# How the projection stage saves its first normalised tile to DRAM: staging buffer, issuing queue, and the waits around both

A Trainium2 kernel in raw Bass, reviewed for correctness before it was run.

## The reference

~~~python
import jax, jax.numpy as jnp
from jax import lax
import numpy as np
D_MODEL = 1024
BATCH = 1
SEQ = 2048
DEPTH = 1
GRID_W = 64
CTX_LEN = 256
MLA_HEADS = 8
MLA_Q_RANK = 256
MLA_KV_RANK = 128
MLA_NOPE = 64
MLA_ROPE = 32
MLA_V = 64
RET_HEADS = 8
RET_DK = 64
RET_DV = 64
RET_CHUNK = 128
N_EXPERTS = 16
EC_CAPACITY = 2
D_EXPERT = 768
Q_BLOCK = 128
ROPE_BASE = 10000.0
EPS = 1e-6
MIX_WIDTH = MLA_HEADS * MLA_V + RET_HEADS * RET_DV
IN_SIZES = (MLA_Q_RANK, MLA_KV_RANK, MLA_ROPE, RET_HEADS * RET_DK, RET_HEADS * RET_DK, RET_HEADS * RET_DV, RET_HEADS * RET_DV)
IN_SPLITS = tuple(int(s) for s in np.cumsum(IN_SIZES)[:-1])
D_IN = int(sum(IN_SIZES))
kernel_name = 'hybrid_mla_retention_ec_dit'
def rmsnorm(x, g):
    xf = x.astype(jnp.float32)
    y = xf * lax.rsqrt(jnp.mean(xf * xf, axis=-1, keepdims=True) + EPS)
    return (y * g.astype(jnp.float32)).astype(x.dtype)
def rope_2d(x, row, col):
    d = x.shape[-1]
    nf = d // 4
    inv = ROPE_BASE ** (-jnp.arange(nf, dtype=jnp.float32) / nf)
    ang = jnp.concatenate([row[:, None] * inv, col[:, None] * inv], axis=-1)
    cos = jnp.cos(ang)[None, :, None, :].astype(x.dtype)
    sin = jnp.sin(ang)[None, :, None, :].astype(x.dtype)
    x1, x2 = x[..., : d // 2], x[..., d // 2:]
    return jnp.concatenate([x1 * cos - x2 * sin, x1 * sin + x2 * cos], axis=-1)
def mla_qkv(cq, ckv, kr, g_q, g_kv, w_uq, w_ukv, row, col):
    B, L, _ = cq.shape
    q = (rmsnorm(cq, g_q) @ w_uq).reshape(B, L, MLA_HEADS, MLA_NOPE + MLA_ROPE)
    kv = (rmsnorm(ckv, g_kv) @ w_ukv).reshape(B, L, MLA_HEADS, MLA_NOPE + MLA_V)
    q_nope, q_rope = q[..., :MLA_NOPE], q[..., MLA_NOPE:]
    k_nope, v = kv[..., :MLA_NOPE], kv[..., MLA_NOPE:]
    k_rope = kr[:, :, None, :]
    if row is not None:
        q_rope = rope_2d(q_rope, row, col)
        k_rope = rope_2d(k_rope, row, col)
    k_rope = jnp.broadcast_to(k_rope, (B, L, MLA_HEADS, MLA_ROPE))
    return (jnp.concatenate([q_nope, q_rope], axis=-1),
            jnp.concatenate([k_nope, k_rope], axis=-1), v)
def block_attention(q, k, v):
    B, L, H, dk = q.shape
    nb = L // Q_BLOCK
    scale = dk ** -0.5
    qb = q.reshape(B, nb, Q_BLOCK, H, dk).transpose(1, 0, 2, 3, 4)
    def one_block(qblk):
        s = jnp.einsum('bqhd,bkhd->bhqk', qblk, k).astype(jnp.float32) * scale
        p = jax.nn.softmax(s, axis=-1).astype(v.dtype)
        return jnp.einsum('bhqk,bkhd->bqhd', p, v)
    out = lax.map(one_block, qb)
    return out.transpose(1, 0, 2, 3, 4).reshape(B, L, H, v.shape[-1])
def retention_qkv(rq, rk, rv, row, col):
    B, L, _ = rq.shape
    q = rq.reshape(B, L, RET_HEADS, RET_DK)
    k = rk.reshape(B, L, RET_HEADS, RET_DK) * (RET_DK ** -0.5)
    v = rv.reshape(B, L, RET_HEADS, RET_DV)
    if row is not None:
        q = rope_2d(q, row, col)
        k = rope_2d(k, row, col)
    return q, k, v
def retention_chunks(q, k, v, log_gamma, r0, inclusive):
    B, L, H, dk = q.shape
    dv = v.shape[-1]
    C = RET_CHUNK
    nc = L // C
    dt = q.dtype
    idx = jnp.arange(C, dtype=jnp.float32)
    diff = idx[:, None] - idx[None, :]
    mask = (diff >= 0) if inclusive else (diff > 0)
    decay_in = jnp.where(mask[None], jnp.exp(log_gamma[:, None, None] * jnp.maximum(diff, 0.0)[None]), 0.0)
    xi = jnp.exp(log_gamma[None, :] * (idx[:, None] + 1.0))
    zeta = jnp.exp(log_gamma[None, :] * (C - 1.0 - idx)[:, None])
    decay_chunk = jnp.exp(log_gamma * C)[None, :, None, None]
    qc = q.reshape(B, nc, C, H, dk)
    kc = k.reshape(B, nc, C, H, dk)
    vc = v.reshape(B, nc, C, H, dv)
    s = jnp.einsum('bnihd,bnjhd->bnhij', qc, kc) * decay_in.astype(dt)
    y_inner = jnp.einsum('bnhij,bnjhe->bnihe', s, vc)
    u = jnp.einsum('bnjhd,bnjhe->bnhde', kc * zeta[:, :, None].astype(dt), vc).astype(jnp.float32)
    def step(r, u_c):
        return decay_chunk * r + u_c, r
    r_fin, r_prev = lax.scan(step, r0, u.transpose(1, 0, 2, 3, 4))
    r_prev = r_prev.transpose(1, 0, 2, 3, 4).astype(dt)
    y_cross = jnp.einsum('bnihd,bnhde->bnihe', qc * xi[:, :, None].astype(dt), r_prev)
    return (y_inner + y_cross).reshape(B, L, H, dv), r_fin
def bidirectional_retention(q, k, v, qc, kc, vc, lg_f, lg_b):
    B = q.shape[0]
    r0 = jnp.zeros((B, RET_HEADS, RET_DK, RET_DV), jnp.float32)
    flip = lambda t: t[:, ::-1]
    yc_f, rc_f = retention_chunks(qc, kc, vc, lg_f, r0, True)
    y_f, _ = retention_chunks(q, k, v, lg_f, rc_f, True)
    yc_b, rc_b = retention_chunks(flip(qc), flip(kc), flip(vc), lg_b, r0, False)
    y_b, _ = retention_chunks(flip(q), flip(k), flip(v), lg_b, rc_b, False)
    return y_f + flip(y_b), yc_f + flip(yc_b)
def retention_out(y, gate, g_ret):
    B, L, H, dv = y.shape
    yf = y.astype(jnp.float32)
    mu = jnp.mean(yf, axis=-1, keepdims=True)
    var = jnp.mean(jnp.square(yf - mu), axis=-1, keepdims=True)
    yn = ((yf - mu) * lax.rsqrt(var + EPS)).reshape(B, L, H * dv) * g_ret.astype(jnp.float32)
    return yn.astype(y.dtype) * jax.nn.silu(gate)
def hybrid_mixer(h, hc, row, col, w_in, g_q, g_kv, w_uq, w_ukv, exp_f, exp_b, g_ret, w_o, want_ctx):
    B, S, _ = h.shape
    Lc = hc.shape[1]
    cq, ckv, kr, rq, rk, rv, rg = jnp.split(h @ w_in, IN_SPLITS, axis=-1)
    cq_c, ckv_c, kr_c, rq_c, rk_c, rv_c, rg_c = jnp.split(hc @ w_in, IN_SPLITS, axis=-1)
    q_a, k_a, v_a = mla_qkv(cq, ckv, kr, g_q, g_kv, w_uq, w_ukv, row, col)
    q_ac, k_ac, v_ac = mla_qkv(cq_c, ckv_c, kr_c, g_q, g_kv, w_uq, w_ukv, None, None)
    o_att = block_attention(q_a, jnp.concatenate([k_a, k_ac], axis=1), jnp.concatenate([v_a, v_ac], axis=1))
    lg_f = jnp.log1p(-jnp.exp2(-exp_f.astype(jnp.float32)))
    lg_b = jnp.log1p(-jnp.exp2(-exp_b.astype(jnp.float32)))
    q_r, k_r, v_r = retention_qkv(rq, rk, rv, row, col)
    q_rc, k_rc, v_rc = retention_qkv(rq_c, rk_c, rv_c, None, None)
    y_r, y_rc = bidirectional_retention(q_r, k_r, v_r, q_rc, k_rc, v_rc, lg_f, lg_b)
    y_lat = jnp.concatenate([o_att.reshape(B, S, MLA_HEADS * MLA_V), retention_out(y_r, rg, g_ret)], axis=-1) @ w_o
    if not want_ctx:
        return y_lat, None
    o_att_c = block_attention(q_ac, k_ac, v_ac)
    y_ctx = jnp.concatenate([o_att_c.reshape(B, Lc, MLA_HEADS * MLA_V), retention_out(y_rc, rg_c, g_ret)], axis=-1) @ w_o
    return y_lat, y_ctx
def expert_choice_ffn(h, w_router, w_gate, w_up, w_down):
    B, L, D = h.shape
    cap = EC_CAPACITY * L // N_EXPERTS
    aff = jax.nn.softmax((h @ w_router).astype(jnp.float32), axis=-1)
    g, idx = lax.top_k(jnp.swapaxes(aff, 1, 2), cap)
    xs = jax.vmap(lambda hb, ib: hb[ib])(h, idx)
    a = jnp.einsum('becd,edf->becf', xs, w_gate)
    u = jnp.einsum('becd,edf->becf', xs, w_up)
    y = jnp.einsum('becf,efd->becd', jax.nn.silu(a) * u, w_down) * g[..., None].astype(h.dtype)
    return jax.vmap(lambda ib, yb: jnp.zeros((L, D), yb.dtype).at[ib.reshape(-1)].add(yb.reshape(-1, D)))(idx, y)
def setup_inputs(seed: int = 0) -> dict:
    key = jax.random.key(seed)
    ks = jax.random.split(key, 24)
    f32 = jnp.float32
    def nrm(k, shape, scale):
        return jax.random.normal(k, shape, f32) * scale
    def gain(k, shape):
        return 1.0 + 0.05 * jax.random.normal(k, shape, f32)
    L = DEPTH
    head_exp = 5.0 + jnp.arange(RET_HEADS, dtype=f32)
    return {
        'x': nrm(ks[0], (BATCH, SEQ, D_MODEL), 1.0),
        'c': nrm(ks[1], (BATCH, D_MODEL), 1.0),
        'ctx': nrm(ks[2], (BATCH, CTX_LEN, D_MODEL), 1.0),
        'c_ctx': nrm(ks[3], (D_MODEL,), 1.0),
        'w_ada': nrm(ks[4], (L, D_MODEL, 6 * D_MODEL), 0.5 * D_MODEL ** -0.5),
        'b_ada': nrm(ks[5], (L, 6 * D_MODEL), 0.02),
        'g_norm_mix': gain(ks[6], (L, D_MODEL)),
        'g_norm_ffn': gain(ks[7], (L, D_MODEL)),
        'w_in': nrm(ks[8], (L, D_MODEL, D_IN), D_MODEL ** -0.5),
        'g_q_lora': gain(ks[9], (L, MLA_Q_RANK)),
        'g_kv_lora': gain(ks[10], (L, MLA_KV_RANK)),
        'w_uq': nrm(ks[11], (L, MLA_Q_RANK, MLA_HEADS * (MLA_NOPE + MLA_ROPE)), MLA_Q_RANK ** -0.5),
        'w_ukv': nrm(ks[12], (L, MLA_KV_RANK, MLA_HEADS * (MLA_NOPE + MLA_V)), MLA_KV_RANK ** -0.5),
        'ret_exp_fwd': head_exp + 0.1 * jax.random.normal(ks[13], (L, RET_HEADS), f32),
        'ret_exp_bwd': head_exp + 0.1 * jax.random.normal(ks[14], (L, RET_HEADS), f32),
        'g_ret': gain(ks[15], (L, RET_HEADS * RET_DV)),
        'w_o': nrm(ks[16], (L, MIX_WIDTH, D_MODEL), MIX_WIDTH ** -0.5),
        'w_router': nrm(ks[17], (L, D_MODEL, N_EXPERTS), D_MODEL ** -0.5),
        'w_exp_gate': nrm(ks[18], (L, N_EXPERTS, D_MODEL, D_EXPERT), D_MODEL ** -0.5),
        'w_exp_up': nrm(ks[19], (L, N_EXPERTS, D_MODEL, D_EXPERT), D_MODEL ** -0.5),
        'w_exp_down': nrm(ks[20], (L, N_EXPERTS, D_EXPERT, D_MODEL), D_EXPERT ** -0.5),
        'g_final': gain(ks[21], (D_MODEL,)),
    }
def reference(x, c, ctx, c_ctx, w_ada, b_ada, g_norm_mix, g_norm_ffn, w_in, g_q_lora, g_kv_lora, w_uq, w_ukv, ret_exp_fwd, ret_exp_bwd, g_ret, w_o, w_router, w_exp_gate, w_exp_up, w_exp_down, g_final):
    S = x.shape[1]
    rows = S // GRID_W
    row = jnp.repeat(jnp.arange(rows, dtype=jnp.float32), GRID_W)
    col = jnp.tile(jnp.arange(GRID_W, dtype=jnp.float32), rows)
    for layer in range(DEPTH):
        last = layer == DEPTH - 1
        mod = jax.nn.silu(c) @ w_ada[layer] + b_ada[layer]
        sh1, sc1, ga1, sh2, sc2, ga2 = (m[:, None, :] for m in jnp.split(mod, 6, axis=-1))
        mod_c = jax.nn.silu(c_ctx) @ w_ada[layer] + b_ada[layer]
        csh1, csc1, cga1, csh2, csc2, cga2 = jnp.split(mod_c, 6)
        h = rmsnorm(x, g_norm_mix[layer]) * (1.0 + sc1) + sh1
        hc = rmsnorm(ctx, g_norm_mix[layer]) * (1.0 + csc1) + csh1
        y, yc = hybrid_mixer(h, hc, row, col, w_in[layer], g_q_lora[layer], g_kv_lora[layer], w_uq[layer], w_ukv[layer], ret_exp_fwd[layer], ret_exp_bwd[layer], g_ret[layer], w_o[layer], not last)
        x = x + ga1 * y
        h = rmsnorm(x, g_norm_ffn[layer]) * (1.0 + sc2) + sh2
        x = x + ga2 * expert_choice_ffn(h, w_router[layer], w_exp_gate[layer], w_exp_up[layer], w_exp_down[layer])
        if not last:
            ctx = ctx + cga1 * yc
            hc = rmsnorm(ctx, g_norm_ffn[layer]) * (1.0 + csc2) + csh2
            ctx = ctx + cga2 * expert_choice_ffn(hc, w_router[layer], w_exp_gate[layer], w_exp_up[layer], w_exp_down[layer])
    return rmsnorm(x, g_final)
_drawn_inputs = setup_inputs
def setup_inputs(seed=0):
    import zlib
    import numpy as np
    out = dict(_drawn_inputs(seed))
    spreads = {}
    factors = {'b_ada': 2.959,
     'g_norm_mix': 3.78,
     'g_norm_ffn': 4.962,
     'g_q_lora': 8.0,
     'g_kv_lora': 8.0,
     'w_uq': 3.123,
     'g_ret': 7.226}
    for name, (base, spread) in spreads.items():
        noise = np.random.default_rng([zlib.crc32(name.encode()), seed]).standard_normal(out[name].shape)
        drawn = base * np.exp(spread * noise) if base else spread * noise
        out[name] = __import__('jax').numpy.asarray(drawn.astype(out[name].dtype))
    for name, factor in factors.items():
        out[name] = (out[name] * factor).astype(out[name].dtype)
    return out
~~~

## The kernel before

This version passed the check below.

Parts that the change does not touch are left out, as marked.

~~~python
import concourse.bass as bass
from concourse import mybir
from contextlib import ExitStack, contextmanager
F32 = mybir.dt.float32
U32 = mybir.dt.uint32
ALU = mybir.AluOpType
ACT = mybir.ActivationFunctionType
AX = mybir.AxisListType
P = 128
D = 1024
KD = D // P
SEQ, CTX = 2048, 256
TC, TM = CTX // P, SEQ // P
T = TC + TM
TOK = T * P
H = 8
NOPE, ROPE, DV = 64, 32, 64
DQ = NOPE + ROPE
QR, KVR = 256, 128
LAT = QR + KVR + ROPE
RW = 512
IN_PARTS = (slice(0, LAT), slice(LAT, LAT + RW), slice(LAT + RW, LAT + 2 * RW))
GRID_W = 64
ROPE_BASE = 10000.0
EPS = 1e-6
E, CAP, FE = 16, 2 * SEQ // 16, 768
KF = FE // P
RK_SCALE = 64 ** -0.5
ATT_SCALE = float(DQ) ** -0.5
N_SHARED_ROWS = 48 + 8 + 8 + 2 + 1
ROW_BADA, ROW_GMIX, ROW_GFFN, ROW_GQ, ROW_GKV = 0, 48, 56, 64, 66
# ... lines 32 to 45 left out
class ParitySignal:
    def __init__(self, nc, ctx, name, n=1):
        self.n = n
        self.sems = [ctx.enter_context(nc.semaphore(f"{name}_{x}")) for x in ("even", "odd")]
    def wait(self, eng, turn, u):
        eng.wait_ge(self.sems[u], turn * (16 * self.n) + (2 - u) * 16 * self.n)
def signals(nc, ctx, stage, steps, dma=(), unprimed=()):
    return {n: Signal(ctx.enter_context(nc.semaphore(f"{stage}_{n}")), per, lead=0 if n in unprimed else 2,
# ... lines 54 to 72 left out
class Settled:
    def __init__(self, nc, ctx):
        self.sem = ctx.enter_context(nc.semaphore("waits_settled"))
    def __call__(self, eng):
        eng.sem_inc(self.sem, 1)
def split_tensor(nc, ctx, name, shape):
    F32R = mybir.dt.float32r
    parts = ctx.enter_context(nc.sbuf_tensor(name, shape, F32R))
# ... lines 81 to 86 left out
def stage_semaphores(nc):
    taken = []
    def sem(name):
        taken.append(nc.alloc_semaphore(name=name))
# ... lines 91 to 105 left out
        dst, src = w["in_whole"][:, 1, :, c], ins["w_in"][0].rearrange("(k p) n -> p k n", p=P)[:, :, c.start + at:c.stop + at]
    elif part == 3:
        dst, src = w["uq"][:, :, :], ins["w_uq"][0].rearrange("(k p) n -> p k n", p=P)
    else:
        ukv = ins["w_ukv"][0].rearrange("p (h c d) -> p h c d", h=H, c=2)
        dst, src = (w["k"], w["v"])[part - 4][:, :, :], ukv[:, :, part - 4, :]
    sp.dma_start(dst, src).then_inc(loaded[part + 1 if part < 3 else 0], 16)
def project(nc, ins, perm, scratch, weights, w_loaded, xt, rope, x_loaded, tables, sg, settled):
    with stage_semaphores(nc) as sem, ExitStack() as ctx:
        def sb(name, shape, dt=F32):
            return ctx.enter_context(nc.sbuf_tensor(name, shape, dt))
        w_in, w_uq, w_k, w_v = (weights[n] for n in ("in", "uq", "k", "v"))
        w_whole = weights["in_whole"]
        xn = sb("x_normed", [P, D])
        xst = sb("x_stats", [P, 2])
        za = sb("z_latent", [P, LAT])
        zst = sb("latent_stats", [P, 4])
        lat = sb("latent_normed", [P, 4 * P])
        krt = sb("kr_terms", [P, 2, ROPE])
        latT = sb("latent_T", [P, 3, P])
        krT = sb("kr_T", [ROPE, P])
        rterm = sb("ret_terms", [P, 2, RW])
        MW = 256
        MODS = 4 * D // MW
        mod_acc = sb("mod_sums", [P, MW])
        mod_bias = sb("mod_bias", [P, 2, MW])
        mod_row = sb("mod_row", [1, MW])
        sb("w_query_gate_room", [P, 2, KD, RW])
        perm["w_qg_at"] = nc.sbuf_base - KD * 2 * RW * 4
        w_qg = perm["w_qg"] = nc.alloc_sbuf_tensor_at("w_query_gate_whole", [P, 2, KD, RW], F32, offset=perm["w_qg_at"])
        mod_w = nc.alloc_sbuf_tensor_at("ada_rest", [P, 2, KD, MW], F32, offset=perm["w_qg_at"] + KD * RW * 4)
        hT, hT_whole = zip(*[split_tensor(nc, ctx, f"h_T{u}", [P, 2, KD, P]) for u in range(2)])
        q_sb = sb("q_rows", [P, H, DQ])
        qr = sb("q_rope_terms", [P, 2, H, ROPE])
        qT_sb = sb("qT_rows", [DQ, H, P])
        k_sb = sb("kT_rows", [P, 4, P])
        v_sb = sb("v_rows", [P, H * DV])
        cos_r, sin_r = rope[:, :, 0:64], rope[:, :, 64:128]
        cos_m, sin_m = rope[:, :, 128:128 + ROPE], rope[:, :, 128 + ROPE:]
        rk, rv = (sb(f"ret_{n}_rows", [P, RW]) for n in "kv")
        kz = sb("k_zeta", [P, H, 2, 64])
        st = [sb(f"chunk_state{u}", [P, RW]) for u in range(2)]
        banks = [ctx.enter_context(nc.psum_tensor(f"bank{b}", [P, 512], F32)) for b in range(8)]
        mod_loaded = ParitySignal(nc, ctx, "ada_rest_loaded", 2)
        zero_state = sem("zero_state")
        w_rounded = sem("w_in_rounded")
        w_rest = sem("w_in_rest")
        NCH = 4
        CW = 2 * D // NCH
        temps = [perm["w_qg_at"]]
        def temp(name, shape, dt=F32):
            n = 4
            for d in shape[1:]:
                n *= d
            n = (n + 31) // 32 * 32
            temps[0] += n
            return nc.alloc_sbuf_tensor_at(name, shape, dt, offset=temps[0] - n)
        wbuf = temp("ada_w", [P, NCH, KD, CW])
        crow = [temp(f"ada_column_rows{j}", [P, CW]) for j in range(2)]
        dist = temp("distances_sb", [P, 2, P])
        cs32 = temp("ada_csilu_padded", [P, KD, 32])
        rows = temp("shared_rows", [N_SHARED_ROWS, P])
        cin = temp("ada_c", [P, 2, KD])
        cexp = temp("ada_cexp", [P, 2, KD])
        one_of = temp("ada_part_sum", [P, 2])
        expo = temp("ret_expo", [P, 2 * H])
        tt = temp("decay_t", [P, 2 * H])
        acc = temp("decay_series", [P, 2 * H])
        small = temp("decay_small", [P, 2 * H])
        lnv = temp("decay_ln", [P, 2 * H])
        big = temp("decay_big", [P, 2 * H], U32)
        zin = temp("zeta_in", [P, 2 * H])
        xin_ = temp("xi_in", [P, 2 * H])
        posb = temp("positions_sb", [P, 6])
        assert temps[0] <= nc.sbuf_usable_end, temps[0]
        decm = perm["decay"]
        csilu = perm["csilu"]
        pcol, prow, psh = banks[0:2], banks[2:4], banks[4]
        s_c = sem("c_loaded")
        s_ident = sem("identity_loaded")
        s_rows = sem("shared_rows_loaded")
        s_small = sem("small_loaded")
        s_w = [sem(f"ada_loaded{j}") for j in range(NCH)]
        s_exp = sem("c_exp")
        s_silu = sem("c_silu")
        s_pad = sem("c_padded")
        s_sel = sem("part_sum_set")
        s_const = sem("constants_set")
        s_tr = sem("shared_transposed")
        s_cols = sem("shared_columns")
        s_ps = sem("ada_in_psum")
# ... lines 197 to 209 left out
                turn(t, t % 2, min(T - 1 - t, 2), True)
        @block.sync
        def _(sp):
            def load_x(row, u):
                sp.dma_start(xt[u][:, :], ins["x_all"][bass.ds(row, P), :]).then_inc(x_loaded.sems[u], 32)
            def load_tables(row, u):
                sp.dma_start(rope[:, u, :], ins["rope_tables"][bass.ds(row, P), :]).then_inc(tables.sems[u], 32)
            def store(t, ready, src, dst, stored):
                sg[ready].wait(sp, t)
                settled(sp)
                sp.dma_start(dst, src).then_inc(sg[stored].sem, 16)
            def load_query_gate(j):
                c = LAT + 3 * RW * j
                sp.dma_start(w_qg[:, j, :, :], ins["w_in"][0].rearrange("(k p) n -> p k n", p=P)[:, :, c:c + RW]).then_inc(perm["w_qg_loaded"][j], 16)
            def load_mod(col, u):
                c = bass.ds(col, MW)
                sp.dma_start(mod_w[:, u, :, :], ins["w_ada"][0].rearrange("(p k) n -> p k n", k=KD)[:, :, c]).then_inc(mod_loaded.sems[u], 32)
                sp.dma_start(mod_bias[0:1, u, :], ins["b_ada"][0:1, c]).then_inc(mod_loaded.sems[u], 32)
            def start_loads():
                w_ada = ins["w_ada"][0].rearrange("(p k) n -> p k n", k=KD)
                def load_ada(n):
                    sp.dma_start(wbuf[:, n], w_ada[:, :, n * CW:(n + 1) * CW]).then_inc(s_w[n], 16)
                sp.dma_start(cin[:, 0, :], ins["c"].rearrange("o (p k) -> (o p) k", k=KD)).then_inc(s_c, 16)
                sp.dma_start(cin[:, 1, :], ins["c_ctx"].rearrange("(p k) -> p k", k=KD)).then_inc(s_c, 16)
                load_ada(0)
                sp.dma_start(perm["ident"][:, :], ins["identity"]).then_inc(s_ident, 16)
                load_x(0, 0)
                for r0, k, src in ((ROW_BADA, 48, ins["b_ada"]), (ROW_GMIX, 8, ins["g_norm_mix"]),
                                   (ROW_GFFN, 8, ins["g_norm_ffn"]), (ROW_GQ, 2, ins["g_q_lora"]),
                                   (ROW_GKV, 1, ins["g_kv_lora"])):
                    sp.dma_start(rows[r0:r0 + k, :], src.rearrange("o (j p) -> (o j) p", p=P)).then_inc(s_rows, 16)
                sp.dma_start(expo[:, 0:H], ins["ret_exp_fwd"].partition_broadcast(P)).then_inc(s_small, 16)
                sp.dma_start(expo[:, H:], ins["ret_exp_bwd"].partition_broadcast(P)).then_inc(s_small, 16)
                sp.dma_start(posb[:, :], ins["positions"]).then_inc(s_small, 16)
                sp.dma_start(dist[:, :, :], ins["distances"]).then_inc(s_small, 16)
                load_ada(1)
                load_project_weights(sp, ins, weights, 0, w_loaded)
                for n in range(2, NCH):
                    load_ada(n)
                load_tables(0, 0)
                load_project_weights(sp, ins, weights, 1, w_loaded)
                load_x(P, 1)
                for part in range(2, 6):
                    load_project_weights(sp, ins, weights, part, w_loaded)
            start_loads()
            def turn(t, u, ahead, queries):
                t0 = t if isinstance(t, int) else None
                row = t * P
                at = bass.ds(row, P)
                if ahead == 2:
                    sg["x_normed"].wait(sp, t)
                    settled(sp)
                    load_x(row + 2 * P, u)
                if ahead:
                    for user in ("ret_k", "kr_lat"):
                        sg[user].wait(sp, t - 1)
                        settled(sp)
                    if queries:
                        sg["q_roped"].wait(sp, t - TC - 1)
                        settled(sp)
                    load_tables(row + P, 1 - u)
                if t0 == 1:
                    sp.wait_ge(zero_state, 2)
                    for w in range(2):
                        load_mod(2 * D + w * MW, w)
                    load_query_gate(0)
                if queries:
                    sg["mod_sums"].wait(sp, t - TC)
                    settled(sp)
                    if ahead == 2:
                        load_mod(t * MW + 2 * D, u)
                store(t, "ret_k", rk[:, :], scratch["rk"][at, :], "rk_stored")
                if ahead:
                    store(t + 1, "hT", hT_whole[1 - u][:, 1, :, :], scratch["h"][bass.ds(row + P, P)], "h_stored")
                store(t, "latT", krT[:, :], scratch["kT"][4, 0:ROPE, at], "kr_stored")
                store(t, "ret_v", rv[:, :], scratch["rv"][at, :], "rv_stored")
                if queries:
                    store(t - TC, "mod_row", mod_row[:, :], scratch["mod_rows"][0:1, bass.ds(t * MW - TC * MW, MW)], "mod_stored")
                if t0 == T - 1:
                    load_query_gate(1)
                store(t, "k_rows", k_sb[:, :, :], scratch["kT"][0:4, :, at].rearrange("a p n -> p a n"), "k_stored")
                store(t, "v_rows", v_sb[:, :], scratch["v"][at, :], "v_stored")
                if t0 == 0:
                    sp.wait_ge(zero_state, 1)
                sg["state"].wait(sp, t - 1)
                settled(sp)
                store(t, "u_back", st[u][:, :], scratch["state"][at, :], "state_stored")
                if queries:
                    store(t - TC, "qT_rows", qT_sb[:, :, :], scratch["qT"][:, :, at].rearrange("h d n -> d h n"), "q_stored")
            loop(sp, turn)
            for n in ("kr_stored", "k_stored", "v_stored", "rk_stored", "rv_stored", "h_stored", "state_stored"):
                sg[n].wait(sp, T - 1)
            sg["q_stored"].wait(sp, TM - 1)
# ... lines 303 to 316 left out
        def _(pe):
            def z(t, u, bank, lo, n):
                for k in range(KD):
                    for i, (hp, wp) in enumerate(((0, 0), (0, 1), (1, 0))):
                        m = pe.matmul(banks[bank][:, 0:n], hT[u][:, hp, k, :], w_in[:, wp, k, lo:lo + n],
                                      start=(k == 0 and i == 0), stop=(k == KD - 1 and i == 2))
                m.then_inc(sg["z_psum"].sem, 1)
            def turn(t, u, ahead, queries):
# ... lines 325 to 355 left out
                if queries:
                    for half in range(2):
                        if half and ahead:
                            sg["hT"].wait(pe, t + 1, 1)
                        for k in range(2):
                            m = pe.matmul(banks[4 + half][:, 0:384], latT[:, k, :], w_uq[:, k, half * 384:(half + 1) * 384],
                                          start=(k == 0), stop=(k == 1))
                        m.then_inc(sg["q_psum"].sem, 1)
                if ahead:
                    sg["hT"].wait(pe, t + 1, 3)
                for j in range(4):
                    m = pe.matmul(banks[6][:, j * P:(j + 1) * P], w_k[:, 2 * j:2 * j + 2, :].rearrange("p h d -> p (h d)"),
# ... lines 368 to 377 left out
                for h in range(H):
                    m = pe.matmul(banks[4][:, h * 64:(h + 1) * 64], kz[:, h, :, :].rearrange("p w d -> p (w d)"),
                                  rv[:, h * 64:(h + 1) * 64], start=True, stop=True)
                m.then_inc(sg["u_psum"].sem, 1)
# ... lines 382 to 416 left out
        def _(act):
# ... lines 418 to 442 left out
            def round_h(t, u):
                sg["z_psum"].wait(act, t - 2)
                for g in range(2):
                    k = slice(4 * g, 4 * g + 4)
                    sg["hT"].wait(act, t, 2 * g + 2)
                    act.activation(hT[u][:, 0, k, :], hT_whole[u][:, 1, k, :], ACT.Copy).then_inc(sg["h_rounded"].sem, 1)
            def turn(t, u, ahead, queries):
                if ahead:
# ... lines 451 to 455 left out
                sg["latT_psum"].wait(act, t - 1)
                act.activation(lat[:, 0:QR], za[:, 0:QR], ACT.Square, accum_out=zst[:, 0:1]).then_inc(sg["lat_rstd"].sem, 1)
                act.activation(lat[:, QR:QR + KVR], za[:, QR:QR + KVR], ACT.Square, accum_out=zst[:, 1:2]).then_inc(sg["lat_rstd"].sem, 1)
                sg["lat_rstd"].wait(act, t, 2)
                act.activation(zst[:, 2:3], zst[:, 0:1], ACT.Ln, bias=perm["eps"][:, :], scale=1.0 / QR).then_inc(sg["lat_rstd"].sem, 1)
                act.activation(zst[:, 3:4], zst[:, 1:2], ACT.Ln, bias=perm["eps"][:, :], scale=1.0 / KVR).then_inc(sg["lat_rstd"].sem, 1)
                sg["lat_rstd"].wait(act, t, 4)
                act.activation(zst[:, 2:4], zst[:, 2:4], ACT.Exp, scale=-0.5).then_inc(sg["lat_rstd"].sem, 1)
                if queries:
                    sg["mod_psum"].wait(act, t - TC)
                    sg["mod_stored"].wait(act, t - TC - 1)
                    act.activation(mod_row[:, :], banks[7][0:1, 0:MW], ACT.Copy).then_inc(sg["mod_row"].sem, 1)
                if ahead:
                    round_h(t + 1, 1 - u)
                sg["z_psum"].wait(act, t, 3)
                sg["rv_stored"].wait(act, t - 1)
                sg["u_psum"].wait(act, t - 1)
                act.activation(rv[:, :], banks[3][:, :], ACT.Copy).then_inc(sg["ret_v"].sem, 1)
                if queries:
                    sg["qT_psum"].wait(act, t - TC - 1)
                    for g in range(2):
                        sg["q_psum"].wait(act, t - TC, g + 1)
                        act.activation(q_sb[:, 4 * g:4 * g + 4, :].rearrange("p h d -> p (h d)"), banks[4 + g][:, 0:384], ACT.Copy).then_inc(sg["q_rows"].sem, 1)
                sg["k_psum"].wait(act, t)
                sg["k_stored"].wait(act, t - 1)
                act.activation(k_sb[:, :, :].rearrange("p a n -> p (a n)"), banks[6][:, :], ACT.Copy).then_inc(sg["k_rows"].sem, 1)
                sg["v_psum"].wait(act, t)
                sg["v_stored"].wait(act, t - 1)
                act.activation(v_sb[:, :], banks[7][:, :], ACT.Copy).then_inc(sg["v_rows"].sem, 1)
                sg["u_psum"].wait(act, t)
                sg["state_stored"].wait(act, t - 1)
                act.activation(st[u][64:128, :], banks[4][64:128, :], ACT.Copy).then_inc(sg["u_back"].sem, 1)
                if queries:
                    sg["q_stored"].wait(act, t - TC - 1)
                    for g in range(2):
                        sg["qT_psum"].wait(act, t - TC, g + 1)
                        act.activation(qT_sb[:, 4 * g:4 * g + 4, :].rearrange("p h n -> p (h n)"), banks[5 + 2 * g][0:DQ, :], ACT.Copy).then_inc(sg["qT_rows"].sem, 1)
            def round_w(part):
                act.wait_ge(w_loaded[1 + part], 16)
                act.activation(w_in[:, 0, :, IN_PARTS[part]], w_whole[:, 1, :, IN_PARTS[part]], ACT.Copy).then_inc(w_rounded, 1)
            act.wait_ge(s_const, 2)
            x_stats(0, 0)
            decay()
            round_w(0)
            round_h(0, 0)
            sg["hT"].wait(act, 0)
            act.dma_start(scratch["h"][0:P], hT_whole[0][:, 1, :, :]).then_inc(sg["h_stored"].sem, 16)
            for part in (1, 2):
                round_w(part)
            loop(act, turn)
        @block.gpsimd
        def _(pool):
            def turn(t, u, ahead, queries):
                sg["ret_k"].wait(pool, t)
                sg["u_psum"].wait(pool, t - 1)
                for w in range(2):
                    pool.tensor_tensor(kz[:, :, w, :], halves(rk[:, :]), last(perm["zeta"][:, w * H:(w + 1) * H], 64), ALU.mult).then_inc(sg["k_zeta"].sem, 1)
                if not queries:
                    return
                n = t - TC
                tables.wait(pool, t, u)
                sg["q_rows"].wait(pool, n)
                x = q_sb[:, :, NOPE:]
                pool.tensor_tensor(qr[:, 0, :, :], x, mid(cos_m[:, u, :], H), ALU.mult).then_inc(sg["q_roped"].sem, 1)
                for half in range(2):
                    o = slice(half * 16, half * 16 + 16)
                    s = slice(NOPE + 16 - half * 16, NOPE + 32 - half * 16)
                    pool.tensor_tensor(qr[:, 1, :, o], q_sb[:, :, s], mid(sin_m[:, u, o], H), ALU.mult).then_inc(sg["q_roped"].sem, 1)
                sg["q_roped"].wait(pool, n, 3)
                pool.tensor_tensor(x, qr[:, 0, :, :], qr[:, 1, :, :], ALU.add).then_inc(sg["q_roped"].sem, 1)
            loop(pool, turn)
        @block.vector
        def _(dve):
            def x_norm(t, u):
                sg["x_rstd"].wait(dve, t)
                sg["xT_psum"].wait(dve, t - 1)
                dve.tensor_scalar(xn[:, :], xt[u][:, :], xst[:, 1:2], None, ALU.mult).then_inc(sg["x_normed"].sem, 1)
            def modulate(t, u):
                sg["z_psum"].wait(dve, t - 2)
                for g in range(2):
                    o = hT_whole[u][:, 1, 4 * g:4 * g + 4, :]
                    sg["xT_psum"].wait(dve, t, g + 1)
                    sc = perm["tile_scale"][:, bass.ds(t, 1), 4 * g:4 * g + 4].rearrange("p o k -> p (o k)")
                    sh = perm["tile_shift"][:, bass.ds(t, 1), 4 * g:4 * g + 4].rearrange("p o k -> p (o k)")
                    dve.tensor_tensor(o, banks[5 + g][:, :].rearrange("p (k n) -> p k n", k=4), last(sc, P), ALU.mult).then_inc(sg["hT"].sem, 1)
                    sg["hT"].wait(dve, t, 2 * g + 1)
                    dve.tensor_tensor(o, o, last(sh, P), ALU.add).then_inc(sg["hT"].sem, 1)
            def rest(t, u):
                sg["h_stored"].wait(dve, t)
                for g in range(2):
                    k = slice(4 * g, 4 * g + 4)
                    sg["h_rounded"].wait(dve, t, g + 1)
                    dve.tensor_tensor(hT[u][:, 1, k, :], hT_whole[u][:, 1, k, :], hT[u][:, 0, k, :].bitcast(F32), ALU.subtract).then_inc(sg["h_rest"].sem, 1)
            def rope_ret(t, u, bank, dst, scale, sig, stored):
                src = halves(banks[bank][:, :])
                a, b = (halves(rterm[:, j, :]) for j in range(2))
                dve.scalar_tensor_tensor(a, src, scale, mid(cos_r[:, u, :], H), ALU.mult, ALU.mult).then_inc(sig.sem, 1)
                for half in range(2):
                    o = slice(half * 32, half * 32 + 32)
                    s = slice(32 - half * 32, 64 - half * 32)
                    dve.scalar_tensor_tensor(b[:, :, o], src[:, :, s], scale, mid(sin_r[:, u, o], H), ALU.mult, ALU.mult).then_inc(sig.sem, 1)
                sig.wait(dve, t, 3)
                stored.wait(dve, t - 1)
                dve.tensor_tensor(dst, rterm[:, 0, :], rterm[:, 1, :], ALU.add).then_inc(sig.sem, 1)
            def modulation_sums(w, u):
                mod_loaded.wait(dve, w, u)
                sg["mod_psum"].wait(dve, w - 1)
                for k in range(KD):
                    if k:
                        sg["mod_sums"].wait(dve, w, k)
                    dve.scalar_tensor_tensor(mod_acc[:, :], mod_w[:, u, k, :], perm["csilu"][:, k, 0:1], mod_acc[:, :] if k else mod_bias[:, u, :],
                                             ALU.mult, ALU.add).then_inc(sg["mod_sums"].sem, 1)
            def advance_state(t, u):
                sg["state"].wait(dve, t - 1)
                sg["u_back"].wait(dve, t)
                after = st[1 - u][0:64, :]
                dve.tensor_tensor(halves(after), halves(st[u][0:64, :]), last(perm["dchunk"][0:64, :], 64), ALU.mult).then_inc(sg["state"].sem, 1)
                sg["state"].wait(dve, t, 1)
                dve.tensor_tensor(after, after, banks[4][0:64, :], ALU.add).then_inc(sg["state"].sem, 1)
            def turn(t, u, ahead, queries):
                if ahead:
                    x_norm(t + 1, 1 - u)
                if not (isinstance(t, int) and t == 0):
                    advance_state(t - 1, 1 - u)
                if queries:
                    modulation_sums(t - TC, u)
                tables.wait(dve, t, u)
                sg["lat_rstd"].wait(dve, t)
                sg["latT_psum"].wait(dve, t - 1)
                kr, c, s = za[:, QR + KVR:], cos_m[:, u, :], sin_m[:, u, :]
                sig = sg["kr_lat"]
                dve.tensor_scalar(lat[:, 0:QR], za[:, 0:QR], zst[:, 2:3], None, ALU.mult).then_inc(sig.sem, 1)
                dve.tensor_scalar(lat[:, QR:QR + KVR], za[:, QR:QR + KVR], zst[:, 3:4], None, ALU.mult).then_inc(sig.sem, 1)
                dve.tensor_tensor(krt[:, 0, :], kr, c, ALU.mult).then_inc(sig.sem, 1)
                dve.tensor_tensor(krt[:, 1, 0:16], kr[:, 16:32], s[:, 0:16], ALU.mult).then_inc(sig.sem, 1)
                dve.tensor_tensor(krt[:, 1, 16:32], kr[:, 0:16], s[:, 16:32], ALU.mult).then_inc(sig.sem, 1)
                sig.wait(dve, t, 5)
# ... lines 593 to 698 left out
def retention(nc, ins, perm, scratch, sg, once, settled):
    with ExitStack() as ctx:
        def sb(name, shape, dt=F32):
            return ctx.enter_context(nc.sbuf_tensor(name, shape, dt))
# ... lines 703 to 705 left out
        w_whole = perm["w_qg"]
        hT, hT_whole = zip(*[split_tensor(nc, ctx, f"chunk_h_T{u}", [P, 2, KD, P]) for u in range(2)])
        rope = sb("chunk_rope_rows", [P, 2, 2 * 64 + 2 * ROPE])
        cos_r, sin_r = rope[:, :, 0:64], rope[:, :, 64:128]
# ... lines 710 to 730 left out
        banks = [ctx.enter_context(nc.psum_tensor(f"rbank{b}", [P, 512], F32)) for b in range(8)]
# ... lines 732 to 747 left out
        def _(sp):
            def load_h(row, u):
                sp.dma_start(hT_whole[u][:, 1, :, :], scratch["h"][bass.ds(row, P)]).then_inc(h_loaded.sems[u], 32)
                sp.dma_start(rope[:, u, :], ins["rope_tables"][bass.ds(row, P), :]).then_inc(h_loaded.sems[u], 32)
            def load_k(row, u):
# ... lines 753 to 815 left out
        def _(pe):
            def z(r, u, bank, part, first):
                for k in range(KD):
                    if first:
                        w_rest.wait(pe, 0, part * KD + k + 1)
                    for i, (hp, wp) in enumerate(((0, w_hi), (0, w_lo), (1, w_hi))):
                        m = pe.matmul(banks[bank][:, :], hT[u][:, hp, k, :], wp[:, part, k, :],
                                      start=(k == 0 and i == 0), stop=(k == KD - 1 and i == 2))
                m.then_inc(sg["z_psum"].sem, 1)
# ... lines 825 to 886 left out
        def _(act):
# ... lines 888 to 904 left out
            def round_h(r, u):
                h_loaded.wait(act, r, u)
                sg["z_psum"].wait(act, r - 2)
                act.activation(hT[u][:, 0, :, :], hT_whole[u][:, 1, :, :], ACT.Copy).then_inc(sg["h_rounded"].sem, 1)
            def gate_exp(r):
                sg["z_psum"].wait(act, r, 2)
# ... lines 911 to 934 left out
        def _(dve):
# ... lines 936 to 939 left out
            def rest_h(r, u):
                sg["h_rounded"].wait(dve, r)
                dve.tensor_tensor(hT[u][:, 1, :, :], hT_whole[u][:, 1, :, :], hT[u][:, 0, :, :].bitcast(F32), ALU.subtract).then_inc(sg["h_rest"].sem, 1)
            def rope_q(r, u):
                sig = sg["ret_q"]
# ... lines 945 to 1024 left out
RETENTION_STEPS = {
# ... lines 1026 to 1030 left out
RETENTION_ONCE = {"power_set": ("mod_row", 1), "first_carry": ("mod_psum", 2), "w_rounded": ("h_rounded", 16), "w_rest": ("h_rest", 16)}
RETENTION_ONCE_DMAS = {"g_ret_loaded": "q_stored", "context_loaded": "state_stored"}
def attention(nc, perm, scratch, sg, settled):
    NB, QB = SEQ // 512, 512
    HB = QB // 2
    S_BANKS = (0, 1, 2, 7)
    BLOCKS = H * NB
    G = 3
    GROUPS = T // G
    PAIRS = T // 2
    HELD = 8
    PAIRS_LATER = [n for n in range(1, PAIRS - 1) if n != HELD // 2]
    with ExitStack() as ctx:
        def sb(name, shape, dt=F32):
            return ctx.enter_context(nc.sbuf_tensor(name, shape, dt))
# ... lines 1046 to 1054 left out
        held = ctx.enter_context(nc.psum_tensor("score_banks", [P, 2, QB], F32))
        low = [held[:, 0, :], held[:, 1, :], ctx.enter_context(nc.psum_tensor("abank2", [P, 512], F32))]
        mx_psum = ctx.enter_context(nc.psum_tensor("max_bank", [P, 2, QB], F32))
        banks = [*low, mx_psum[:, 0, :], mx_psum[:, 1, :],
                 *[ctx.enter_context(nc.psum_tensor(f"abank{b}", [P, 512], F32)) for b in range(5, 8)]]
        kq_loaded, v_loaded = ParitySignal(nc, ctx, "head_kq_loaded", 3), ParitySignal(nc, ctx, "head_v_loaded")
        ones_set = ctx.enter_context(nc.semaphore("ones_set"))
# ... lines 1062 to 1066 left out
        THIRD = TOK // 3
# ... lines 1068 to 1316 left out
ATTENTION_STEPS = {"rounded": 6, "rest": 6, "s_psum": 18, "scores": 18, "max_keys": 10, "max_T": 1, "max_rep": 1,
                   "max_psum": 1, "shifted": 6, "probs": 6, "out_psum": 1, "out_stored": 3}
ATTENTION_STEPS_AGAIN = {"summed": ("q_psum", 5), "valued": ("q_rows", 1), "raw": ("q_roped", 1)}
ATTENTION_DMAS = ("out_stored",)
def mix_out(nc, ins, perm, scratch, sg, w_loaded, settled):
    with ExitStack() as ctx:
        def sb(name, shape, dt=F32):
            return ctx.enter_context(nc.sbuf_tensor(name, shape, dt))
# ... lines 1325 to 1327 left out
        KH = KD // 2
# ... lines 1329 to 1339 left out
        sums_loaded = ctx.enter_context(nc.semaphore("att_sums_moved"))
# ... lines 1341 to 1343 left out
        banks = [ctx.enter_context(nc.psum_tensor(f"obank{b}", [P, 512], F32)) for b in range(7)]
        x_loaded, att_loaded = ParitySignal(nc, ctx, "x_again_loaded"), ParitySignal(nc, ctx, "att_tile_loaded")
        inv_loaded = ParitySignal(nc, ctx, "att_inverse_loaded", 2)
        r_loaded = ctx.enter_context(nc.semaphore("w_router_loaded"))
        power = sb("x2_minus_half", [P, 1])
        power_set = ctx.enter_context(nc.semaphore("x2_minus_half_set"))
        ffn_folded = ctx.enter_context(nc.semaphore("ffn_rows_folded"))
# ... lines 1351 to 1561 left out
MIX_OUT_STEPS = {"x2": 3, "x2_stored": 1, "x2_normed": 1, "xn_stored": 1, "y_psum": 2, "h2T": 2,
                 "x2T_psum": 2, "r_psum": 1, "router": 3, "router_exp": 1, "x2_rstd": 3}
MIX_OUT_STEPS_AGAIN = {"x2_scaled": ("x_normed", 1), "mix_rounded": ("k_rows", 2), "mix_rest": ("v_rows", 2), "w_o_rounded": ("k_zeta", 4), "w_o_rest": ("ret_v", 4), "att_scaled": ("ret_k", 1), "inverted": ("u_back", 1)}
MIX_OUT_DMAS = ("x2_stored", "xn_stored")
def experts(nc, ins, perm, scratch, out, sg, d_loaded, settled):
    Y_BANKS = (3, 4, 5, 2)
    BITS = 30
    with ExitStack() as ctx:
        def sb(name, shape, dt=F32):
            return ctx.enter_context(nc.sbuf_tensor(name, shape, dt))
        BF16 = mybir.dt.bfloat16
        F32R = mybir.dt.float32r
        M = TM
        FG = 4
        GC = 2 * P
        NG, ND = FE // GC, 2 * KF
        RING = 6
        gu_at = nc.sbuf_base
        w_gu, w_gu_whole = zip(*[split_tensor(nc, ctx, f"w_gate_up{c}", [P, 2, 2, KD, GC]) for c in range(NG)])
        HELD = 2 * 2 * KD * GC // D
        rows_in = [nc.alloc_sbuf_tensor_at(f"final_in{c}", [P, HELD, D], F32, offset=gu_at + c * HELD * D * 4) for c in range(M // HELD)]
        w_d, w_d_whole = zip(*[split_tensor(nc, ctx, f"w_down{i}", [P, 2, 512]) for i in range(RING)])
        HALF = M // 2
        SEG = P // E
        ROUNDS = BITS // 2
# ... lines 1587 to 1633 left out
        banks = [ctx.enter_context(nc.psum_tensor(f"ebank{b}", [P, 512], F32)) for b in range(8)]
        consts_loaded = ctx.enter_context(nc.semaphore("search_consts_loaded"))
        gu_loaded = [ctx.enter_context(nc.semaphore(f"w_gate_up_loaded{c}")) for c in range(NG)]
        picked = ctx.enter_context(nc.semaphore("pick_steps"))
        counted = ctx.enter_context(nc.semaphore("search_counted"))
        steps_set = ctx.enter_context(nc.semaphore("search_steps_set"))
        values_split = ctx.enter_context(nc.semaphore("token_values_split"))
        values_rest = ctx.enter_context(nc.semaphore("token_values_rest"))
        picked_pe = ctx.enter_context(nc.semaphore("pick_sums"))
        g_loaded = ctx.enter_context(nc.semaphore("g_final_loaded"))
        in_loaded = [ctx.enter_context(nc.semaphore(f"final_in_loaded{g}")) for g in range(M // FG)]
        squared = ctx.enter_context(nc.semaphore("final_squared"))
        rstd = ctx.enter_context(nc.semaphore("final_rstd"))
        normed = ctx.enter_context(nc.semaphore("final_normed"))
        stored = ctx.enter_context(nc.semaphore("final_stored"))
        own_gathered = ctx.enter_context(nc.semaphore("own_rows_gathered"))
        own_summed = ctx.enter_context(nc.semaphore("own_rows_summed"))
        own_squared = ctx.enter_context(nc.semaphore("own_rows_squared"))
        own_rstd = ctx.enter_context(nc.semaphore("own_rows_rstd"))
        own_normed = ctx.enter_context(nc.semaphore("own_rows_normed"))
        own_stored = ctx.enter_context(nc.semaphore("own_rows_stored"))
        block = ctx.enter_context(nc.Block())
        aff = perm["aff"]
        LAST = E - 1
# ... lines 1658 to 1780 left out
        def _(pe):
            PASSES = ((0, 0), (0, 1), (1, 0))
# ... lines 1783 to 2122 left out
EXPERT_STEPS = {"gu_psum": 6, "d_psum": 12, "slots": 4, "gathered": 2, "scattered": 2, "rows_added": 1, "y_rows": 4, "one_hot": 18,
                "slots_psum": 1, "xT_psum": 4, "gate_exp": 6, "hidden": 12}
EXPERT_STEPS_AGAIN = {"gu_rounded": ("x_rstd", 6), "gu_rest": ("xT_psum", 6),
                      "d_rounded": ("hT", 12), "d_rest": ("z_psum", 12),
                      "gathered_rounded": ("lat_rstd", 4), "gathered_rest": ("kr_lat", 4),
                      "hid_rounded": ("latT_psum", 6), "hid_rest": ("latT", 6)}
EXPERT_DMAS = ("gathered", "scattered")
PROJECT_STEPS = {
    "kr_stored": 1, "k_stored": 1, "v_stored": 1, "rk_stored": 1, "rv_stored": 1, "h_stored": 1, "state_stored": 1,
    "q_stored": 1,
    "x_rstd": 3, "x_normed": 1, "xT_psum": 2, "hT": 4, "h_rounded": 2, "h_rest": 2, "z_psum": 3, "z_latent": 1,
    "lat_rstd": 5, "kr_lat": 6, "latT_psum": 1, "latT": 4, "q_psum": 2, "q_rows": 2, "q_roped": 4, "qT_psum": 2,
    "qT_rows": 2, "k_psum": 1, "k_rows": 1, "v_psum": 1, "v_rows": 1, "ret_k": 4, "ret_v": 1, "k_zeta": 2,
    "u_psum": 1, "u_back": 1, "state": 2, "mod_sums": 8, "mod_psum": 1, "mod_row": 1, "mod_stored": 1,
}
PROJECT_DMAS = ("kr_stored", "k_stored", "v_stored", "rk_stored", "rv_stored", "h_stored", "state_stored", "q_stored", "mod_stored")
def program(nc, ins, out, stages=9, dbg=None):
    with ExitStack() as ctx:
        def sb(name, shape, dt=F32):
            return ctx.enter_context(nc.sbuf_tensor(name, shape, dt))
        def dram(name, shape):
            return nc.dram_tensor(name, shape, F32).ap()
# ... lines 2145 to 2176 left out
        perm["w_qg_loaded"] = [ctx.enter_context(nc.semaphore(f"w_{n}_loaded")) for n in ("query", "gate")]
# ... lines 2178 to 2180 left out
        with ExitStack() as mixer:
            def msb(name, shape):
                return mixer.enter_context(nc.sbuf_tensor(name, shape, F32))
# ... lines 2184 to 2189 left out
            with ExitStack() as projection:
                weights = {n: projection.enter_context(nc.sbuf_tensor(f"w_{n}_sb", shape, F32)) for n, shape in
                           (("uq", [P, 2, H * DQ]), ("k", [P, H, NOPE]), ("v", [P, H, DV]))}
                weights["in"], weights["in_whole"] = split_tensor(nc, projection, "w_in_sb", [P, 2, KD, LAT + 2 * RW])
                w_loaded = [projection.enter_context(nc.semaphore(f"proj_weights_loaded{n}")) for n in range(4)]
                xt = [projection.enter_context(nc.sbuf_tensor(f"x_tile{u}", [P, D], F32)) for u in range(2)]
                rope = projection.enter_context(nc.sbuf_tensor("rope_rows", [P, 2, 2 * 64 + 2 * ROPE], F32))
# ... lines 2197 to 2215 left out
        if dbg is not None:
            with nc.semaphore("dbgs") as ds_, nc.Block() as blk:
# ... lines 2218 to 2222 left out
_INS = ["c", "c_ctx", "w_ada", "b_ada", "g_norm_mix", "g_norm_ffn", "w_in", "g_q_lora", "g_kv_lora", "w_uq", "w_ukv",
# ... lines 2224 to 2256 left out
def kernel(**inputs):
# ... lines 2258 to 2263 left out
    ins = {n[3:]: nc.dram_tensor(n, a.shape, mybir.dt.from_np(a.dtype), kind="ExternalInput").ap()
           for n, a in arrays.items()}
    out = nc.dram_tensor("out_rows", (1, SEQ, D), F32, kind="ExternalOutput").ap()
# ... lines 2267 to 2270 left out
~~~

## The change

The first tile's modulated activations must reach `scratch["h"]` before the vector engine overwrites them with the rounding remainder. The old code made `rest(0)` wait for a full DRAM store. The new code has the idle Pool engine copy the tile into `kz`, which the chunk loop does not need until its first `k_zeta`, and stores from that copy on the sync queue. The vector engine then waits only for a short on-chip copy, and the scalar engine no longer issues a DMA in its prologue.

~~~diff
--- before.py
+++ after.py
@@ -147,8 +147,10 @@
         st = [sb(f"chunk_state{u}", [P, RW]) for u in range(2)]
         banks = [ctx.enter_context(nc.psum_tensor(f"bank{b}", [P, 512], F32)) for b in range(8)]
         mod_loaded = ParitySignal(nc, ctx, "ada_rest_loaded", 2)
         zero_state = sem("zero_state")
+        h_kept = sem("first_h_kept")
+        kept = kz[:, :, :, :].rearrange("p h w d -> p (h w d)").rearrange("p (k n) -> p k n", k=KD)
         w_rounded = sem("w_in_rounded")
         w_rest = sem("w_in_rest")
         NCH = 4
         CW = 2 * D // NCH
@@ -251,8 +253,10 @@
                 load_x(P, 1)
                 for part in range(2, 6):
                     load_project_weights(sp, ins, weights, part, w_loaded)
             start_loads()
+            sp.wait_ge(h_kept, 2)
+            sp.dma_start(scratch["h"][0:P], kept).then_inc(sg["h_stored"].sem, 16)
             def turn(t, u, ahead, queries):
                 t0 = t if isinstance(t, int) else None
                 row = t * P
                 at = bass.ds(row, P)
@@ -497,18 +501,18 @@
             x_stats(0, 0)
             decay()
             round_w(0)
             round_h(0, 0)
-            sg["hT"].wait(act, 0)
-            act.dma_start(scratch["h"][0:P], hT_whole[0][:, 1, :, :]).then_inc(sg["h_stored"].sem, 16)
             for part in (1, 2):
                 round_w(part)
             loop(act, turn)
         @block.gpsimd
         def _(pool):
             def turn(t, u, ahead, queries):
                 sg["ret_k"].wait(pool, t)
                 sg["u_psum"].wait(pool, t - 1)
+                if t == 0:
+                    sg["h_stored"].wait(pool, 0)
                 for w in range(2):
                     pool.tensor_tensor(kz[:, :, w, :], halves(rk[:, :]), last(perm["zeta"][:, w * H:(w + 1) * H], 64), ALU.mult).then_inc(sg["k_zeta"].sem, 1)
                 if not queries:
                     return
@@ -522,8 +526,11 @@
                     s = slice(NOPE + 16 - half * 16, NOPE + 32 - half * 16)
                     pool.tensor_tensor(qr[:, 1, :, o], q_sb[:, :, s], mid(sin_m[:, u, o], H), ALU.mult).then_inc(sg["q_roped"].sem, 1)
                 sg["q_roped"].wait(pool, n, 3)
                 pool.tensor_tensor(x, qr[:, 0, :, :], qr[:, 1, :, :], ALU.add).then_inc(sg["q_roped"].sem, 1)
+            for g in range(2):
+                sg["hT"].wait(pool, 0, 2 * g + 2)
+                pool.tensor_copy(kept[:, 4 * g:4 * g + 4, :], hT_whole[0][:, 1, 4 * g:4 * g + 4, :]).then_inc(h_kept, 1)
             loop(pool, turn)
         @block.vector
         def _(dve):
             def x_norm(t, u):
@@ -540,11 +547,14 @@
                     dve.tensor_tensor(o, banks[5 + g][:, :].rearrange("p (k n) -> p k n", k=4), last(sc, P), ALU.mult).then_inc(sg["hT"].sem, 1)
                     sg["hT"].wait(dve, t, 2 * g + 1)
                     dve.tensor_tensor(o, o, last(sh, P), ALU.add).then_inc(sg["hT"].sem, 1)
             def rest(t, u):
-                sg["h_stored"].wait(dve, t)
+                if t:
+                    sg["h_stored"].wait(dve, t)
                 for g in range(2):
                     k = slice(4 * g, 4 * g + 4)
+                    if t == 0:
+                        dve.wait_ge(h_kept, g + 1)
                     sg["h_rounded"].wait(dve, t, g + 1)
                     dve.tensor_tensor(hT[u][:, 1, k, :], hT_whole[u][:, 1, k, :], hT[u][:, 0, k, :].bitcast(F32), ALU.subtract).then_inc(sg["h_rest"].sem, 1)
             def rope_ret(t, u, bank, dst, scale, sig, stored):
                 src = halves(banks[bank][:, :])
~~~

## The check

The check is the build for the chip, then a run in the instruction-level simulator with its race detector on. The run must end, and the outputs must be finite and agree with the reference within bounds. The ways it can end:

A. it passes
B. a data race: two accesses to the same memory (SBUF, PSUM or DRAM) that nothing orders, a PSUM bank conflict among them
C. a semaphore race: a wait that different increments can meet, or an increment or clear that is not ordered with a wait and can change what the wait sees
D. deadlock or hang: instructions wait on each other for ever, whether the build finds the cycle, the simulator stops, or the run times out
E. NaN or inf turns up in an output or on the way
F. wrong values: finite, but they differ from the reference by more than the check allows
G. a read of memory that was never written or still holds another tile's data, or an access out of bounds
H. the build refuses the kernel: no space, an operand or instruction that the hardware rules do not allow, or a check of the builder such as low-precision accumulation
I. the chip stops the program with an error

## The review, before the run

**`h_stored`: least trusted.** The semaphore counts 16 per tile. With a lead of two tiles, tile 0 is complete at 48 and tile 1 at 64.

Before the change, `rest(0)` waited for tile 0's store. The vector engine runs `modulate(1)` only after `rest(0)`, and SP's `store(t + 1, "hT", ...)` needs `hT(1)`. So tile 1's store could not be issued until tile 0's had landed, and one DMA at a time counted on this semaphore.

Now `rest` has `if t:` around that wait. The only wait for tile 0 alone is Pool's `sg["h_stored"].wait(pool, 0)`. The path to store 1 runs as follows:
- SP issues the `kept` DMA and enters turn 0. It waits for `x_normed(0)`, `ret_k(0)` and `hT(1)`.
- `hT(1)` needs `xT_psum(1)` from PE and `x_rstd(1)` from ACT.
- PE waits for `hT(t + 1, 3)` before the `w_k` matmuls. Those precede the `u` matmuls that consume `kz`, so Pool's turn 0 cannot be upstream of `hT(1)`.

No visible path makes store 1 wait for store 0 or for Pool's wait. Both DMAs add 16 to `h_stored`, and Pool's threshold of 48 can be met by increments of either. The Trainium skill's page "DMA: Bandwidth & Descriptors" says DMAs of one queue do not complete in order, and that two in flight on one semaphore can pass a wait early. The kernel avoids this elsewhere: `x_loaded`, `tables` and `mod_loaded` keep one semaphore per parity. The other visible stores are mostly gated on their predecessor, as with `rk_stored` and `state_stored`. If the wait passes early, Pool writes `kz` while store 0 still reads it. In real time store 0 probably finishes first, but a happens-before check does not use that.

**`kz` address overlay: second risk.** `temp` lays prologue buffers over this area. From `w_qg_at`, `kz` spans bytes 66560–70656. `crow` spans 65536–69632 and `dist` spans 69632–70656. The second Pool copy therefore writes over `dist`.
- `crow` feeds the scale and shift that `modulate(0)` uses, so its readers should come before `hT(0)`.
- `dist` is presumably read in the vector engine's `decay()`. `x_rstd(0)` does not cover it.
- It is ordered if the vector engine runs that `decay()` before `modulate(0)`, since Pool waits for `hT(0)`. Those lines are not shown. `start_loads()` loads `dist` before the last ada chunks, which makes that plausible.

**Copy against remainder.** Pool waits for `hT` steps 2 and 4, each after its group's shift add. `rest(0)` waits for `h_kept` 1 and 2 before overwriting the same groups. Safe.

**`h_kept` counts.** There are two increments from one in-order engine. The waits are 1 and 2 on the vector engine and 2 on SP. Safe.

**Deadlock.** SP now blocks on `h_kept` before its loop, but every load that tile 0 needs is in `start_loads()`. Pool's turn 0 waits for a DMA already issued by then. No cycle.

**Final drain.** SP waits for `h_stored` at `T - 1`, the full total, so retention reads complete rows.

**Layout.** `kz` holds 8·2·64 = 1024 floats per partition, and `kept` views them as 8×128, matching `scratch["h"][0:P]`. Both sides are F32 and all 1024 are written before the DMA reads them.

**Engine legality.** Pool copies SBUF to SBUF, with no PSUM operand.

**ACT.** Dropping its `hT` wait is safe because `round_h` waits for both groups itself.

**Symbolic `t`.** `if t:` and `t == 0` lack the `isinstance` guard used elsewhere. A truthy comparison would add only waits already met. Only an exception from truth testing would hurt.

**Numerics.** Stored values are unchanged.

Chances: A 23%, B 17%, C 50%, D 2%, E 1%, F 1%, G 1%, H 4%, I 1%.

Forecast: C

## The result

The version failed with a semaphore race.

~~~text
SemaphoreRace: SP (I-235) increments semaphore 105:proj_h_stored from 48 to 64 and is not ordered after Pool (I-4357)'s wait for it >= 48, which can be met by SP (I-221) (incremented it to 48) and also by this update: on hardware the wait may pass after either.
~~~

## The repair

A later version passed the same check. Against the failing version:

~~~diff
--- before.py
+++ after.py
@@ -277,18 +277,21 @@
                     for w in range(2):
                         load_mod(2 * D + w * MW, w)
                     load_query_gate(0)
                 if queries:
                     sg["mod_sums"].wait(sp, t - TC)
                     settled(sp)
                     if ahead == 2:
                         load_mod(t * MW + 2 * D, u)
                 store(t, "ret_k", rk[:, :], scratch["rk"][at, :], "rk_stored")
+                if t0 == 0:
+                    sg["h_stored"].wait(sp, 0)
+                    sp.sem_inc(h_kept, 1)
                 if ahead:
                     store(t + 1, "hT", hT_whole[1 - u][:, 1, :, :], scratch["h"][bass.ds(row + P, P)], "h_stored")
                 store(t, "latT", krT[:, :], scratch["kT"][4, 0:ROPE, at], "kr_stored")
                 store(t, "ret_v", rv[:, :], scratch["rv"][at, :], "rv_stored")
                 if queries:
                     store(t - TC, "mod_row", mod_row[:, :], scratch["mod_rows"][0:1, bass.ds(t * MW - TC * MW, MW)], "mod_stored")
                 if t0 == T - 1:
                     load_query_gate(1)
                 store(t, "k_rows", k_sb[:, :, :], scratch["kT"][0:4, :, at].rearrange("a p n -> p a n"), "k_stored")
@@ -505,19 +508,19 @@
             for part in (1, 2):
                 round_w(part)
             loop(act, turn)
         @block.gpsimd
         def _(pool):
             def turn(t, u, ahead, queries):
                 sg["ret_k"].wait(pool, t)
                 sg["u_psum"].wait(pool, t - 1)
                 if t == 0:
-                    sg["h_stored"].wait(pool, 0)
+                    pool.wait_ge(h_kept, 3)
                 for w in range(2):
                     pool.tensor_tensor(kz[:, :, w, :], halves(rk[:, :]), last(perm["zeta"][:, w * H:(w + 1) * H], 64), ALU.mult).then_inc(sg["k_zeta"].sem, 1)
                 if not queries:
                     return
                 n = t - TC
                 tables.wait(pool, t, u)
                 sg["q_rows"].wait(pool, n)
                 x = q_sb[:, :, NOPE:]
                 pool.tensor_tensor(qr[:, 0, :, :], x, mid(cos_m[:, u, :], H), ALU.mult).then_inc(sg["q_roped"].sem, 1)
~~~

## Which parts matter

Each of these was run through the same check:

- only the part of the repair at lines 286 to 286 (from `if ahead:`) of the failing version: passed the check
- only the part of the repair at lines 514 to 514 (from `sg["h_stored"].wait(pool, 0)`) of the failing version: deadlocked ("DeadlockException: Deadlock detected! / simulate(): machine quiescent with 7 timeline(s) still parked — deadlock: /   core 0 I-1151: parked on SemWait { wait: SyncWait { sync_type: semaphore, id: 131, ant_name: Some("proj_k_zeta"), wait_mode: sem_ge_imm, wait_value: Some(6), wait_reg: None }, receive_overhead_ns: 12 }")

## Why

**The fault.** Tile 0's store and tile 1's store both count on `h_stored`, and after the change nothing makes the second wait for the first to land. One wait, on Pool, relies on telling them apart.

The values follow from the lead of two and 16 per tile: `h_stored` starts at 32, tile 0 takes it to 48 and tile 1 to 64. After that start, two places in the lines shown increment it. One is the prologue DMA `sp.dma_start(scratch["h"][0:P], kept).then_inc(sg["h_stored"].sem, 16)`. The other is `store(t + 1, "hT", ...)`, whose first use is in turn 0, for tile 1. So I-221, which goes to 48, is the prologue DMA, and I-235, from 48 to 64, is tile 1's store. Pool's wait for at least 48 is the new `sg["h_stored"].wait(pool, 0)`.

In code order, SP issues the `kept` DMA and enters turn 0. It waits there for `x_normed`, `ret_k(0)` and then, inside `store`, `hT(1)`. None of these says that the first DMA has landed. Pool's wait comes after its own `ret_k(0)` wait. It does not lie upstream of tile 1's store either: PE waits for `sg["hT"].wait(pe, t + 1, 3)` before the matmuls that precede the `kz` consumers. Both DMAs may therefore be in flight while Pool waits for 48, and increments of either can satisfy it.

Before the change, `rest` always ran `sg["h_stored"].wait(dve, t)`, so tile 0's store had landed before the vector engine changed tile 0. The old version passed, so some path from there reached tile 1's store. The order of `rest(0)` and `modulate(1)` on the vector engine is in lines left out. The new `if t:` removed that wait for tile 0, and the ordering went with it.

**The repair.** The SP part, placed before `store(t + 1, "hT", ...)`, passed by itself. The effective line is `sg["h_stored"].wait(sp, 0)`. SP now issues tile 1's store only when the count is already 48, so 48 can come only from tile 0's store. This cures the fault, because the two DMAs no longer overlap on one semaphore. Pool's original wait becomes sound without being changed.

That run also contained `sp.sem_inc(h_kept, 1)`. With Pool's old wait in place nothing waits for a third `h_kept`, so by the code this line did nothing there. A run with the SP wait alone was not run.

The Pool part, `pool.wait_ge(h_kept, 3)`, does not cure anything alone. Pool's two copies are the only increments of `h_kept`, so it stops at 2. Pool then parks in turn 0 at the wait for 3, ahead of its `k_zeta` increments. Tile 0's `k_zeta` would be complete at (2 + 1)·2 = 6, which is the value at which the tool shows I-1151 parked. The third increment does not exist in that version. In the full repair, the Pool part only moves the same fact to another semaphore.

**Not involved.** The copy into `kz`, the `h_kept` waits on the vector engine, the overlay of `kz` on the prologue buffers and the removal of the scalar engine's DMA all stay in the repaired versions that passed.

**Not settled.** The runs do not show whether tile 1's increments ever reach the count early in practice.

## On a chip

It could spoil the stored rows of tile 0, but not this kernel's output, since `retention` never loads those rows. The Trainium skill's page "DMA: Bandwidth & Descriptors" says the engines of a DMA, up to 16 of them, finish independently, and that two DMAs in flight on one semaphore can pass a wait early, with stale data observed on trn2. Here Pool could then overwrite `kz` while tile 0's store still reads it, putting wrong rows into `scratch["h"]`; how often the timing allows this is not shown.

## The review in hindsight

The review named the fault and chose the right letter. The deciding step was to ask what `rest(0)` had been ordering besides its own data: "and one DMA at a time counted on this semaphore." It then traced tile 1's store back through `hT(1)` and found that "No visible path makes store 1 wait for store 0 or for Pool's wait." The position of PE's `hT(t + 1, 3)` wait ahead of the `kz` consumers closed the visible route by which Pool could have come first. The values 48 and 64 match the tool's message.

Its second risk, the overlay of `kz` on `dist`, was worked out correctly in bytes. It depended on lines left out, and the later version kept the overlay and passed.

## What to carry to other kernels

When a wait is removed or moved to another engine, list what else it ordered, above all whether it kept a later DMA on the same semaphore from being issued. For each wait on a DMA semaphore, check that no increment beyond those it counts can be issued until the transfers it waits for have landed, or give each transfer in flight its own semaphore. When a repair moves a wait to another semaphore, check that the matching increment exists: here the moved wait by itself deadlocked.
